# A change to a kernel

A Trainium2 kernel in Tile for eight cores. Each change is traced through the code before it is run; then its result is given, and at the end why.

## The inputs

From the reference program:

~~~python
D_MODEL = 1024
BATCH = 1
SEQ = 1024
DEPTH = 1
GRID_W = 64
N_META = 16
EPS = 1e-6
NA_HEADS = 8
NA_HEAD_DIM = 64
NA_WIDTH = NA_HEADS * NA_HEAD_DIM
NA_WIN_H = 8
NA_WIN_W = 16
HG_HEADS = 4
HG_DK = 128
HG_DV = 128
HG_KDIM = HG_HEADS * HG_DK
HG_VDIM = HG_HEADS * HG_DV
HG_CHUNK = 16
D_FF = 4 * D_MODEL
IN_SPLIT = (NA_WIDTH, NA_WIDTH, NA_WIDTH,
            HG_KDIM, HG_KDIM, HG_KDIM, HG_VDIM, HG_VDIM,
            D_MODEL, D_MODEL)
IN_COLS = sum(IN_SPLIT)
kernel_name = "hybrid_natten_hgrn2_griffin_block"
_drawn_inputs = setup_float32
def setup_float32(seed: int = 0) -> dict:
    key = jax.random.key(0)
    ks = jax.random.split(key, 14)
    f32 = jnp.float32
    nrm = lambda k, shape, s: jax.random.normal(k, shape, f32) * s
    return {
        "x": nrm(ks[0], (BATCH, SEQ, D_MODEL), 1.0),
        "meta_tokens": nrm(ks[1], (N_META, D_MODEL), 1.0),
        "w_in": nrm(ks[2], (DEPTH, D_MODEL, IN_COLS), D_MODEL ** -0.5),
        "w_na_out": nrm(ks[3], (DEPTH, NA_WIDTH, D_MODEL), NA_WIDTH ** -0.5),
        "w_hg_out": nrm(ks[4], (DEPTH, HG_VDIM, D_MODEL), HG_VDIM ** -0.5),
        "w_o": nrm(ks[5], (DEPTH, D_MODEL, D_MODEL), D_MODEL ** -0.5),
        "w_up": nrm(ks[6], (DEPTH, D_MODEL, D_FF), D_MODEL ** -0.5),
        "w_down": nrm(ks[7], (DEPTH, D_FF, D_MODEL), D_FF ** -0.5),
        "norm_mix": 1.0 + nrm(ks[8], (DEPTH, D_MODEL), 0.05),
        "norm_mlp": 1.0 + nrm(ks[9], (DEPTH, D_MODEL), 0.05),
        "norm_final": 1.0 + nrm(ks[10], (D_MODEL,), 0.05),
        "hg_norm": 1.0 + nrm(ks[11], (DEPTH, HG_VDIM), 0.05),
        "na_rpb": nrm(ks[12], (DEPTH, NA_HEADS, 2 * NA_WIN_H - 1, 2 * NA_WIN_W - 1), 0.1),
        "hg_lb_logits": nrm(ks[13], (2, DEPTH + 1, HG_KDIM), 0.5),
    }
def setup_float32(seed=0):
    import zlib
    import numpy as np
    out = dict(_drawn_inputs(seed))
    spreads = {}
    factors = {'hg_norm': 3.246, 'na_rpb': 8.0, 'hg_lb_logits': 3.418}
    for name, (base, spread) in spreads.items():
        noise = np.random.default_rng([zlib.crc32(name.encode()), seed]).standard_normal(out[name].shape)
        drawn = base * np.exp(spread * noise) if base else spread * noise
        out[name] = __import__('jax').numpy.asarray(drawn.astype(out[name].dtype))
    for name, factor in factors.items():
        out[name] = (out[name] * factor).astype(out[name].dtype)
    return out
def setup_inputs():
    return {k: jnp.asarray(v).astype(jnp.bfloat16) for k, v in setup_float32(0).items()}
~~~

## The kernel

This version passes the check below.

~~~python
import numpy as np
import ml_dtypes
import concourse.bass as bass
from concourse import mybir
from concourse.replica_groups import PhysicalAddress, get_dma_mask_from_physical, logical_to_physical_core_id
AF = mybir.ActivationFunctionType
OP = mybir.AluOpType
AX = mybir.AxisListType
BF = mybir.dt.bfloat16
F32 = mybir.dt.float32
U16 = mybir.dt.uint16
GROUPS = [list(range(8))]
EPS = 1e-6
NEG = -1e30
NSLAB = 11
KT_RANGE = [(0, 4), (0, 4), (0, 5), (1, 6), (2, 7), (3, 8), (4, 8), (4, 8)]
def input_shard_spec():
    return {}
def _tables():
    b = ml_dtypes.bfloat16
    eye = np.eye(128, dtype=np.float32)
    w = np.arange(64)[None, :, None]
    c = np.arange(64)[None, None, :]
    d = np.arange(31)[:, None, None]
    g = (w - c + 15 == d).astype(np.float32).reshape(31, 4096)
    jr = np.zeros((15, 17), np.float32)
    for j in range(15):
        jr[j, 1 + j] = 1
    small = np.zeros((2, 128, 78), np.float32)
    for a in range(2):
        for cc in range(64):
            st = min(max(cc - 8, 0), 48)
            for ww in range(64):
                if not (st <= ww < st + 16):
                    small[:, a * 64 + cc, ww] = NEG
        for j in range(10):
            if not (-4 <= (j - 4) - a <= 3):
                small[:, a * 64:(a + 1) * 64, 64 + j] = NEG
    p = np.arange(128)
    msk = np.zeros((2, 128, 6, 32), np.uint16)
    s = np.arange(128)[:, None] % 32
    t = np.arange(32)[None, :]
    for dr in range(2):
        small[dr, :, 74] = 1 - dr
        small[dr, :, 75] = (p // 32) % 2 == dr
        small[dr, :, 76] = (p // 64) % 2 == dr
        msk[dr, :, 0] = (s == t)
        for i, h in enumerate((1, 2, 4, 8, 16)):
            es, et = (s // h) % 2, (t // h) % 2
            msk[dr, :, 1 + i] = (s // (2 * h) == t // (2 * h)) & (es == dr) & (et == 1 - dr)
    return eye.astype(b), g.astype(b), jr.astype(b), small.astype(b), msk
def kernel(tc, ins, outs):
    nc = tc.nc
    out = outs[0]
    perm_np, g_np, jr_np, small_np, msk_np = _tables()
    permd = nc.inline_tensor(perm_np, name="c_perm")
    gd = nc.inline_tensor(g_np, name="c_g")
    jrd = nc.inline_tensor(jr_np, name="c_jr")
    smalld = nc.inline_tensor(small_np, name="c_small")
    mskd = nc.inline_tensor(msk_np, name="c_msk")
    pid = nc.partition_id()
    dirv = pid % 2
    hd = pid // 2
    x = ins["x"][0]
    w_in = ins["w_in"][0]
    wv = w_in.rearrange("(k p) f -> p k f", p=128)
    from contextlib import ExitStack
    with ExitStack() as es:
        es.enter_context(tc.manual_schedule())
        P1 = es.enter_context(tc.sbuf_pool(name="p1", bufs=1))
        slabs = es.enter_context(tc.sbuf_pool(name="slabs", bufs=NSLAB))
        ps = es.enter_context(tc.psum_pool(name="ps", bufs=2))
        PA = es.enter_context(tc.sbuf_pool(name="pa", bufs=1))
        early = ExitStack()
        P2 = early.enter_context(tc.sbuf_pool(name="p2", bufs=1))
        wk = early.enter_context(tc.sbuf_pool(name="wk", bufs=2))
        sm = P1
        def psum(shape, dt, tag, bufs):
            return ps.tile(shape, dt, tag=tag, name="ps_" + tag, bufs=bufs)
        def mm_t():
            return psum([128, 512], F32, "mm", 2)
        nhalf = P1.tile([128, 8], F32, name="nhalf")
        nc.gpsimd.memset(nhalf[:], -0.5)
        perm = P1.tile([128, 128], BF, name="perm")
        xo = P1.tile([128, 1024], BF, name="xo")
        nc.sync.dma_start(out=xo[:], in_=x[bass.ds(pid * 128, 128), :])
        wg = [None] * 5
        wgv = [wv[:, :, 3584 + 512 * j: 4096 + 512 * j] for j in range(5)]
        wg[0] = slabs.tile([128, 8, 512], BF, tag="slab", name="slab", bufs=NSLAB)
        nc.scalar.dma_start(out=wg[0][:, 0:2], in_=wgv[0][:, 0:2])
        aT = PA.tile([128, 8, 8, 128], BF, name="aT", tag="aT")
        aTd = aT[:].rearrange("p r k t -> p r (k t)")
        gather = ExitStack()
        cc = gather.enter_context(tc.collective(replica_groups=GROUPS, shared_outs=[aTd], sems=1))
        nc.sync.dma_start(out=perm[:], in_=permd[:, :])
        I_ = perm[:]
        dumm = P1.tile([128, 512], BF, name="dumm")
        nc.vector.memset(dumm[:], 0.0)
        warm = P1.tile([128, 1], F32, name="warm")
        nc.scalar.activation(warm[:], nhalf[:, 0:1], AF.Tanh)
        gl = P1.tile([18, 128], BF, name="gl")
        nc.scalar.dma_start(out=gl[0:8, :], in_=ins["norm_mix"][0].rearrange("(k p) -> k p", p=128))
        nc.scalar.dma_start(out=gl[8:16, :], in_=ins["norm_mlp"][0].rearrange("(k p) -> k p", p=128))
        nc.scalar.dma_start(
            out=gl[16:18, :], in_=ins["hg_lb_logits"][bass.ds(dirv, 1), :, bass.ds(hd * 128, 128)].rearrange("o l p -> (o l) p"))
        wp = mm_t()
        for i in range(8):
            nc.tensor.matmul(wp[:], lhsT=dumm[:, 0:128], rhs=dumm[:], start=True, stop=True)
        wz = P2.tile([128, 8, 128], BF, name="wz")
        wq = P2.tile([128, 8, 128], BF, name="wq")
        wvi = P2.tile([128, 8, 192], BF, name="wvi")
        wqk = P2.tile([128, 8, 128], BF, name="wqk")
        jr = P2.tile([15, 17], BF, name="jr")
        nc.sync.dma_start(out=jr[:], in_=jrd[:, :])
        G = P2.tile([31, 64, 64], BF, name="G", tag="G")
        rpb = P2.tile([15, 31], BF, name="rpb")
        nc.sync.dma_start(out=rpb[:], in_=ins["na_rpb"][0][bass.ds(pid, 1), :, :].rearrange("o p f -> p (o f)"))
        nc.sync.dma_start(out=G[:], in_=gd[:, :].rearrange("p (w c) -> p w c", c=64))
        nc.sync.dma_start(out=wg[0][:, 2:8], in_=wgv[0][:, 2:8])
        nc.sync.dma_start(out=wz[:], in_=wv[:, :, bass.ds(2048 + dirv * 512 + hd * 128, 128)])
        small = P1.tile([128, 78], BF, name="small")
        nc.sync.dma_start(out=small[:], in_=smalld[bass.ds(dirv, 1), :, :].rearrange("o p f -> p (o f)"))
        msk = P2.tile([128, 6, 32], U16, name="msk")
        nc.sync.dma_start(out=msk[:], in_=mskd[bass.ds(dirv, 1), :, :, :].rearrange("o p a b -> p (o a) b"))
        xm = P2.tile([16, 1024], BF, name="xm")
        nc.sync.dma_start(out=xm[:], in_=ins["meta_tokens"][:, :])
        def slab(src, shape):
            t = slabs.tile(shape, BF, tag="slab", name="slab", bufs=NSLAB)
            nc.sync.dma_start(out=t[:], in_=src)
            return t
        def wg_slab(j):
            wg[j] = slab(wgv[j], [128, 8, 512])
        D = P2.tile([128, 8, 32], BF, name="D")
        nc.gpsimd.memset(D[:], 0.0)
        VI = P2.tile([128, 8, 193], BF, name="VI")
        nc.gpsimd.memset(VI[:, :, 192:193], 1.0)
        VIm = P2.tile([16, 193], BF, name="VIm")
        nc.gpsimd.memset(VIm[:, 192:193], 1.0)
        glT = P1.tile([128, 18], F32, name="glT")
        gmix, gmlp, lg = glT[:, 0:8], glT[:, 8:16], glT[:, 16:18]
        aTo = P2.tile([128, 8, 128], BF, name="aTo")
        aTm = P2.tile([128, 8, 16], BF, name="aTm")
        def rstd_of(ms, n, parts, name):
            v = P1.tile([128, 4], F32, tag="ms", name="ms", bufs=4)
            r = P1.tile([128, 4], F32, tag="rs", name="rs", bufs=6)
            nc.gpsimd.tensor_scalar(out=v[:parts, :n], in0=ms, scalar1=EPS, scalar2=None, op0=OP.add)
            nc.gpsimd.tensor_tensor(out=r[:parts, :n], in0=v[:parts, :n], in1=nhalf[:parts, :n], op=OP.pow)
            return r
        def mean_sq(dst, src, parts, on_act):
            junk = wk.tile([128, 1024], BF, tag="junk%d" % on_act, name="junk", bufs=1)
            if on_act:
                nc.scalar.activation(junk[:parts, :], src, AF.Square, scale=1.0 / 32, accum_out=dst)
            else:
                nc.vector.scalar_tensor_tensor(out=junk[:parts, :], in0=src, scalar=1.0 / 1024, in1=src,
                                               op0=OP.mult, op1=OP.mult, accum_out=dst)
        ssqx = P2.tile([128, 9], F32, name="ssqx")
        def own_tokens():
            junk = wk.tile([128, 1024], BF, tag="junk1", name="junk", bufs=1)
            nc.scalar.activation(junk[:, 0:512], xo[:, 0:512], AF.Square, scale=1.0 / 32, accum_out=ssqx[:, 0:1])
            nc.vector.scalar_tensor_tensor(out=junk[:, 512:1024], in0=xo[:, 512:1024], scalar=1.0 / 1024, in1=xo[:, 512:1024],
                                           op0=OP.mult, op1=OP.mult, accum_out=ssqx[:, 1:2])
            v = P1.tile([128, 4], F32, tag="ms", name="ms", bufs=4)
            r = P1.tile([128, 4], F32, tag="rs", name="rs", bufs=6)
            nc.gpsimd.tensor_scalar(out=v[:, 0:1], in0=ssqx[:, 0:1], scalar1=ssqx[:, 1:2], scalar2=EPS, op0=OP.add, op1=OP.add)
            nc.gpsimd.tensor_tensor(out=r[:, 0:1], in0=v[:, 0:1], in1=nhalf[:, 0:1], op=OP.pow)
            tp0 = psum([128, 18], BF, "tp", 1)
            nc.tensor.transpose(tp0[:], gl[:], perm[:18, :18])
            nc.vector.tensor_copy(glT[:], tp0[:])
            bias_rows()
            xs = P2.tile([128, 1024], BF, name="xs")
            for hh in range(2):
                sl = slice(hh * 512, hh * 512 + 512)
                nc.vector.tensor_scalar(out=xs[:, sl], in0=xo[:, sl], scalar1=r[:, 0:1], scalar2=None, op0=OP.mult)
            tps = []
            for hh in range(2):
                tp = psum([128, 4, 128], BF, ("tp", "hg")[hh], 1)
                for k in range(4):
                    nc.tensor.transpose(tp[:, k, :], xs[:, (4 * hh + k) * 128:(4 * hh + k + 1) * 128], I_)
                tps.append(tp)
            nc.vector.tensor_tensor(out=aTo[:, 0:4, :], in0=tps[0][:], in1=gmix[:, 0:4].unsqueeze(2).to_broadcast([128, 4, 128]), op=OP.mult)
            for k in (6, 7):
                nc.scalar.activation(aTo[:, k, :], tps[1][:, k - 4, :], AF.Copy, scale=gmix[:, k:k + 1])
            nc.vector.tensor_tensor(out=aTo[:, 4:6, :], in0=tps[1][:, 0:2, :], in1=gmix[:, 4:6].unsqueeze(2).to_broadcast([128, 2, 128]), op=OP.mult)
        def x_meta_stat():
            mean_sq(ssqx[:16, 8:9], xm[:], 16, True)
            r = rstd_of(ssqx[:16, 8:9], 1, 16, "m")
            nc.vector.tensor_scalar(out=xm[:], in0=xm[:], scalar1=r[:16, 0:1], scalar2=None, op0=OP.mult)
        def gather_tokens():
            (recv,) = cc.sems
            inc = cc.remote_dma_broadcast_einops(aTd, aTo[:].rearrange("p k t -> p (k t)"), remote_sem=recv, repeat="R p f -> S p R f")
            nc.gpsimd.memset(wq[:, 0, 0:1], 0.0)
            x_meta_stat()
            cc.wait_inc(recv, inc, acquire=[aTd])
            gather.close()
        def x_meta():
            p = psum([128, 8, 16], BF, "tp", 1)
            for k in range(8):
                nc.tensor.transpose(p[:, k, :], xm[:, k * 128:(k + 1) * 128], perm[:16, :16])
            nc.vector.tensor_tensor(out=aTm[:], in0=p[:], in1=gmix.unsqueeze(2).to_broadcast([128, 8, 16]), op=OP.mult)
        a_c = P2.tile([128, 1], F32, name="a_c")
        na_c = P2.tile([128, 1], F32, name="na_c")
        oma = P2.tile([128, 1], F32, name="oma")
        dl = P2.tile([128, 1], F32, name="dl")
        def gate_consts():
            nc.vector.tensor_tensor(out=dl[:], in0=lg[:, 0:1], in1=lg[:, 1:2], op=OP.subtract)
            nc.scalar.activation(dl[:], dl[:], AF.Tanh, scale=0.5)
            nc.vector.tensor_scalar(out=a_c[:], in0=dl[:], scalar1=-0.25, scalar2=0.25, op0=OP.mult, op1=OP.add)
            nc.vector.tensor_scalar(out=na_c[:], in0=a_c[:], scalar1=-1.0, scalar2=None, op0=OP.mult)
            nc.vector.tensor_scalar(out=oma[:], in0=a_c[:], scalar1=-1.0, scalar2=1.0, op0=OP.mult, op1=OP.add)
        f = P2.tile([128, 1040], F32, name="f")
        K = P2.tile([128, 1040], BF, name="K")
        q2 = P2.tile([128, 1024], BF, name="q2")
        Q = P2.tile([128, 1024], BF, name="Q")
        qT = P2.tile([64, 1024], BF, name="qT")
        kT = P2.tile([64, 1040], BF, name="kT")
        def proj(p, w, g):
            for k in range(8):
                nc.tensor.matmul(p[:], lhsT=w[:, k, :], rhs=aT[:, 4 * g:4 * g + 4, k, :], start=(k == 0), stop=(k == 7))
        def zfk(p, c0, n):
            sl = slice(c0, c0 + n)
            th = wk.tile([128, 512], F32, tag="th", name="th", bufs=3)
            nc.scalar.activation(th[:, :n], p[:, :n], AF.Tanh, scale=0.5)
            nc.vector.tensor_scalar(out=f[:, sl], in0=th[:, :n], scalar1=a_c[:], scalar2=oma[:], op0=OP.mult, op1=OP.add)
            nc.gpsimd.tensor_scalar(out=K[:, sl], in0=th[:, :n], scalar1=na_c[:], scalar2=a_c[:], op0=OP.mult, op1=OP.add)
        def qfin(p, g):
            sl = slice(g * 512, g * 512 + 512)
            tq = wk.tile([128, 512], F32, tag="th", name="tq", bufs=3)
            nc.scalar.activation(tq[:], p[:], AF.Tanh, scale=0.5)
            nc.vector.scalar_tensor_tensor(out=q2[:, sl], in0=tq[:], scalar=1.0, in1=p[:], op0=OP.add, op1=OP.mult)
            nc.vector.tensor_tensor(out=Q[:, sl], in0=q2[:, sl], in1=f[:, sl], op=OP.mult)
        FQ = []
        def fill(us):
            while us > 0 and FQ:
                try:
                    us -= next(FQ[0])
                except StopIteration:
                    FQ.pop(0)
        def upto(n):
            while len(FQ) > n:
                fill(0.01)
        def zqk_meta():
            p = mm_t()
            for k in range(8):
                nc.tensor.matmul(p[:, 0:16], lhsT=wz[:, k, :], rhs=aTm[:, k, :], start=(k == 0), stop=(k == 7))
            for k in range(8):
                nc.tensor.matmul(p[:, 16:32], lhsT=wqk[:, k, :], rhs=aTm[:, k, :], start=(k == 0), stop=(k == 7))
            zfk(p, 1024, 16)
            nc.scalar.activation(kT[:, 1024:1040], p[64:128, 16:32], AF.Copy)
            yield 0.45
        def values(j):
            p = mm_t()
            for tt in range(2):
                for k in range(8):
                    nc.tensor.matmul(p[:, tt * 192:(tt + 1) * 192], lhsT=aT[:, 2 * j + tt, k, :],
                                     rhs=wvi[:, k, :], start=(k == 0), stop=(k == 7))
                    if tt * k < 7:
                        yield 0.1
            nc.scalar.activation(VI[:, 2 * j:2 * j + 2, 0:192], p[:, 0:384].rearrange("p (a b) -> p a b", a=2), AF.Copy)
            yield 0.1
        def values_meta():
            p = mm_t()
            for k in range(8):
                nc.tensor.matmul(p[:16, 0:192], lhsT=aTm[:, k, :], rhs=wvi[:, k, :], start=(k == 0), stop=(k == 7))
                if k < 7:
                    yield 0.1
            nc.scalar.activation(VIm[:, 0:192], p[:16, 0:192], AF.Copy)
            yield 0.1
        def qk(c0, n):
            p = mm_t()
            for k in range(8):
                nc.tensor.matmul(p[:, :n], lhsT=wqk[:, k, :],
                                 rhs=aT[:, c0 // 128:c0 // 128 + 4, k, :], start=(k == 0), stop=(k == 7))
                if k < 7:
                    yield n / 2000
            nc.scalar.activation(qT[:, c0:c0 + n], p[0:64, :n], AF.Copy, scale=0.125)
            nc.scalar.activation(kT[:, c0:c0 + n], p[64:128, :n], AF.Copy)
            yield n / 2000
        R = P2.tile([31, 17], BF, name="R")
        def bias_rows():
            p = psum([128, 512], F32, "hg", 1)
            nc.tensor.matmul(p[:31, 0:17], lhsT=rpb[:], rhs=jr[:], start=True, stop=True)
            nc.vector.tensor_copy(R[:], p[:31, 0:17])
        def bias_tables():
            tb = psum([128, 64, 16], F32, "S", 2)
            for w_ in range(64):
                for a in range(2):
                    nc.tensor.matmul(tb[64 * a:64 * a + 64, w_, :], lhsT=G[:, w_, :], rhs=R[:, 1 - a:17 - a], start=True, stop=True,
                                     skip_group_check=True)
                if w_ < 63:
                    yield 0.055
            nc.vector.tensor_tensor(out=T2[:], in0=tb[:].rearrange("p w m -> p m w"),
                                    in1=small[:, 0:64].unsqueeze(1).to_broadcast([128, 16, 64]), op=OP.add)
            nc.vector.tensor_tensor(out=T2i[:], in0=T2[:, 3:13, :], in1=small[:, 64:74].unsqueeze(2).to_broadcast([128, 10, 64]), op=OP.add)
            yield 0.02
        T2 = P2.tile([128, 16, 64], BF, name="T2")
        T2i = P2.tile([128, 10, 64], BF, name="T2i")
        fl = P2.tile([128, 3], F32, name="fl")
        src = dirv
        dst = dirv * (-1) + 1
        Fs = [f] + [P2.tile([128, 1024 >> (l + 1)], F32, name="F%d" % (l + 1)) for l in range(7)]
        tag = ("hg", "tp")
        def tree_ps(g, l, n):
            t = psum([128, 512], F32, tag[g], 1)[:, 0:4 * n] if l % 2 else psum([128, 1024], F32, "S", 2)[:, 0:4 * n]
            return t.rearrange("p (a b) -> p a b", a=4)
        def small_level(g, rhs, mi):
            pl = tree_ps(g, mi, 32)
            for c in range(4):
                for j in range(4):
                    o = g * 512 + c * 128 + 32 * j
                    nc.tensor.matmul(pl[32 * j:32 * j + 32, c, :], lhsT=K[:, o:o + 32], rhs=rhs[:, o:o + 32],
                                     start=True, stop=True, skip_group_check=True)
            return lambda: nc.vector.copy_predicated(D[:, 4 * g:4 * g + 4, :], msk[:, mi, :].unsqueeze(1).to_broadcast([128, 4, 32]), pl[:])
        def level(g, l):
            if l < 0:
                return small_level(g, q2, 0)()
            h = 1 << l
            n = 512 >> l
            cs = slice(4 * g, 4 * g + 4)
            post = None
            if h <= 16:
                post = small_level(g, Q, 1 + l)
            elif h == 32:
                for j in range(4):
                    nc.vector.tensor_copy(A[32 * j:32 * j + 32, cs, 32 * j:32 * j + 32], D[32 * j:32 * j + 32, cs, :])
                pl = tree_ps(g, 6, 32)
                for c in range(4):
                    for j in range(4):
                        o = g * 512 + c * 128
                        nc.tensor.matmul(pl[32 * j:32 * j + 32, c, :], lhsT=K[:, o + 32 * j:o + 32 * j + 32],
                                         rhs=Q[:, o + 32 * (j ^ 1):o + 32 * (j ^ 1) + 32], start=True, stop=True, skip_group_check=True)
                for j in range(4):
                    nc.scalar.activation(A[32 * j:32 * j + 32, cs, 32 * (j ^ 1):32 * (j ^ 1) + 32], pl[32 * j:32 * j + 32, :, :], AF.Copy,
                                         scale=fl[32 * j:32 * j + 32, 1:2])
            else:
                pl = tree_ps(g, 7, 64)
                for c in range(4):
                    for b in range(2):
                        o = g * 512 + c * 128
                        nc.tensor.matmul(pl[64 * b:64 * b + 64, c, :], lhsT=K[:, o + 64 * b:o + 64 * b + 64],
                                         rhs=Q[:, o + 64 * (1 - b):o + 64 * (1 - b) + 64], start=True, stop=True, skip_group_check=True)
                for b in range(2):
                    nc.scalar.activation(A[64 * b:64 * b + 64, cs, 64 * (1 - b):64 * (1 - b) + 64], pl[64 * b:64 * b + 64, :, :], AF.Copy,
                                         scale=fl[64 * b:64 * b + 64, 2:3])
            nb = 512 // (2 * h)
            sl = slice(g * 512, g * 512 + 512)
            qv = Q[:, sl].rearrange("p (b u h) -> p b u h", u=2, h=h)
            kv = K[:, sl].rearrange("p (b u h) -> p b u h", u=2, h=h)
            fv = Fs[l][:, g * n:g * n + n].rearrange("p (b u) -> p b u", u=2)
            def upd(eng, v, ui, fi):
                vu = v[:, :, bass.ds(ui, 1), :]
                eng.tensor_tensor(out=vu, in0=vu, in1=fv[:, :, bass.ds(fi, 1)].unsqueeze(3).to_broadcast([128, nb, 1, h]), op=OP.mult)
            upd(nc.gpsimd, kv, src, dst)
            upd(nc.vector, qv, dst, src)
            if post:
                post()
            nc.vector.tensor_tensor(out=Fs[l + 1][:, g * n // 2:g * n // 2 + n // 2], in0=fv[:, :, 0], in1=fv[:, :, 1], op=OP.mult)
        def meta_state():
            fm = P2.tile([128, 16], F32, name="fm")
            nc.gpsimd.tensor_copy(fm[:], f[:, 1024:1040])
            n = 16
            for l in range(4):
                h = 1 << l
                kv = K[:, 1024:1040].rearrange("p (b u h) -> p b u h", u=2, h=h)
                fv = fm[:, 0:n].rearrange("p (b u) -> p b u", u=2)
                nc.gpsimd.tensor_tensor(out=kv[:, :, 0, :], in0=kv[:, :, 0, :], in1=fv[:, :, 1:2].to_broadcast([128, n // 2, h]), op=OP.mult)
                if l < 3:
                    fn = P2.tile([128, n // 2], F32, name="fm%d" % l)
                    nc.gpsimd.tensor_tensor(out=fn[:], in0=fv[:, :, 0], in1=fv[:, :, 1], op=OP.mult)
                    fm = fn
                    n //= 2
        S = [P2.tile([128, 128], F32, name="S%d" % c, tag="Sst", bufs=3) for c in range(1)]
        KTm = P2.tile([16, 128], BF, name="KTm")
        def state0():
            tp = psum([128, 128], BF, "mm", 2)
            nc.tensor.transpose(tp[:16, :], K[:, 1024:1040], I_)
            nc.vector.tensor_copy(KTm[:], tp[:16, :])
            yield 0.1
        def state0b():
            p = mm_t()
            nc.tensor.matmul(p[:, 0:128], lhsT=KTm[:], rhs=VIm[:, 0:128], start=True, stop=True)
            nc.vector.tensor_scalar(out=S[0][:], in0=p[:, 0:128], scalar1=fl[:, 0:1], scalar2=None, op0=OP.mult)
            nc.scalar.activation(Sb[:, bass.ds(dirv * 7, 1), :], S[0][:].unsqueeze(1), AF.Copy)
            yield 0.1
        def kt(g):
            tp = psum([128, 4, 128], BF, "mm", 2)
            for c in range(4):
                nc.tensor.transpose(tp[:, c, :], K[:, g * 512 + c * 128:g * 512 + (c + 1) * 128], I_)
            nc.vector.tensor_copy(KT[:, 4 * g:4 * g + 4, :], tp[:])
            yield 0.3
        def states():
            pl = psum([128, 8, 128], F32, "S", 2)
            for c in range(8):
                nc.tensor.matmul(pl[:, c, :], lhsT=KT[:, c, :], rhs=VI[:, c, 0:128], start=True, stop=True, skip_group_check=True)
            for j in range(7):
                c = j + dirv * (7 - 2 * j)
                c1 = j + 1 + dirv * (5 - 2 * j)
                S.append(P2.tile([128, 128], F32, name="S%d" % (j + 1), tag="Sst", bufs=3))
                nc.vector.scalar_tensor_tensor(out=S[j + 1][:].unsqueeze(1), in0=S[j][:].unsqueeze(1), scalar=Fs[7][:, bass.ds(c, 1)],
                                               in1=pl[:, bass.ds(c, 1), :], op0=OP.mult, op1=OP.add)
                nc.scalar.activation(Sb[:, bass.ds(c1, 1), :], S[j + 1][:].unsqueeze(1), AF.Copy)
            yield 0.6
        shg = P1.tile([128, 8, 128], BF, name="shg")
        def scan_out(g):
            p = psum([128, 4, 128], F32, "mm", 2)
            for j in range(4):
                c = 4 * g + j
                nc.tensor.matmul(p[:, j, :], lhsT=A[:, c, :], rhs=VI[:, c, 0:128], start=True, stop=False, skip_group_check=True)
                nc.tensor.matmul(p[:, j, :], lhsT=Q[:, c * 128:(c + 1) * 128], rhs=Sb[:, c, :], start=False, stop=True, skip_group_check=True)
                if j < 3:
                    yield 0.14
            nc.vector.tensor_copy(shg[:, 4 * g:4 * g + 4, :], p[:])
            yield 0.14
        sna = P1.tile([128, 8, 64], BF, name="sna")
        at = {}
        def att_a(i):
            t0, t1 = KT_RANGE[i]
            nk = t1 - t0
            wkeys = nk * 128
            sp = psum([128, 1024], F32, "S", 2)
            qs = qT[:, i * 128:(i + 1) * 128]
            tbl = T2i if nk == 5 else T2
            m0 = 0 if nk == 5 else 2 * t0 - 2 * i + 7
            nc.tensor.matmul(sp[:, 0:512], lhsT=I_, rhs=tbl[:, m0:m0 + 8, :], start=True, stop=False, skip_group_check=True)
            nc.tensor.matmul(sp[:, 0:512], lhsT=qs, rhs=kT[:, t0 * 128:t0 * 128 + 512], start=False, stop=True, skip_group_check=True)
            if nk == 5:
                nc.tensor.matmul(sp[:, 512:640], lhsT=I_, rhs=tbl[:, 8:10, :], start=True, stop=False, skip_group_check=True)
                nc.tensor.matmul(sp[:, 512:640], lhsT=qs, rhs=kT[:, t0 * 128 + 512:t0 * 128 + 640], start=False, stop=True, skip_group_check=True)
            nc.tensor.matmul(sp[:, wkeys:wkeys + 16], lhsT=qs, rhs=kT[:, 1024:1040], start=(nk == 4), stop=True, skip_group_check=True)
            nmx = wk.tile([128, 1], F32, tag="nmx", name="nmx", bufs=3)
            nc.vector.tensor_reduce(out=nmx[:], in_=sp[:, 0:wkeys + 16], op=OP.max, axis=AX.X, negate=True)
            pe = wk.tile([128, 656], BF, tag="pe", name="pe", bufs=3)
            nc.scalar.activation(pe[:, 0:wkeys + 16], sp[:, 0:wkeys + 16], AF.Exp, bias=nmx[:])
            at[i] = pe
        def att_b(i):
            t0, t1 = KT_RANGE[i]
            nk = t1 - t0
            wkeys = nk * 128
            pe = at[i]
            bank = psum([128, 1024], BF, tag[i % 2], 1)
            tp = bank[:, 0:768].rearrange("p (a b) -> p a b", a=6)
            for j in range(nk):
                nc.tensor.transpose(tp[:, j, :], pe[:, j * 128:(j + 1) * 128], I_)
            nc.tensor.transpose(tp[:16, nk, :], pe[:, wkeys:wkeys + 16], I_)
            pT = wk.tile([128, 6, 128], BF, tag="pT", name="pT", bufs=2)
            nc.vector.tensor_copy(pT[:, 0:nk, :], tp[:, 0:nk, :])
            nc.scalar.activation(pT[:16, nk, :], tp[:16, nk, :], AF.Copy)
            at[i] = (pT, bank)
        def att_c(i):
            t0, t1 = KT_RANGE[i]
            nk = t1 - t0
            pT, bank = at[i]
            p = bank[:, 768:1024].bitcast(F32)
            for j in range(nk):
                nc.tensor.matmul(p[:, 0:65], lhsT=pT[:, j, :], rhs=VI[:, t0 + j, 128:193], start=(j == 0), stop=False, skip_group_check=True)
            nc.tensor.matmul(p[:, 0:65], lhsT=pT[:16, nk, :], rhs=VIm[:, 128:193], start=False, stop=True, skip_group_check=True)
            rc = wk.tile([128, 1], F32, tag="rc", name="rc", bufs=3)
            nc.vector.reciprocal(rc[:], p[:, 64:65])
            nc.vector.tensor_scalar(out=sna[:, i, :], in0=p[:, 0:64], scalar1=rc[:], scalar2=None, op0=OP.mult)
        Gg = P1.tile([128, 512], BF, name="Gg")
        g2 = P2.tile([128, 512], F32, name="g2")
        gt = P1.tile([128, 2048], BF, name="gt")
        def gate(j):
            p = mm_t()
            if j == 0:
                for k in range(8):
                    nc.tensor.matmul(p[:], lhsT=aTo[:, k, :], rhs=wg[j][:, k, :], start=(k == 0), stop=(k == 7))
                    if k < 7:
                        yield 0.26
                tg = wk.tile([128, 512], F32, tag="th", name="tg", bufs=3)
                nc.scalar.activation(tg[:], p[:], AF.Tanh, scale=0.5)
                nc.vector.scalar_tensor_tensor(out=g2[:], in0=tg[:], scalar=1.0, in1=p[:], op0=OP.add, op1=OP.mult)
            else:
                for q in range(4):
                    for k in range(8):
                        nc.tensor.matmul(p[:, q * 128:(q + 1) * 128], lhsT=wg[j][:, k, q * 128:(q + 1) * 128], rhs=aTo[:, k, :],
                                         start=(k == 0), stop=(k == 7))
                        if q * k < 21:
                            yield 0.066
                nc.scalar.activation(gt[:, (j - 1) * 512:j * 512], p[:], AF.Tanh, scale=0.5)
            yield 0.066
        rna = P1.tile([128, 8, 64], BF, name="rna")
        rhg = P1.tile([128, 8, 128], BF, name="rhg")
        def a2a(dst, src, behind=None):
            with tc.collective(replica_groups=GROUPS, shared_outs=[dst[:]], sems=1) as cc:
                (recv,) = cc.sems
                inc = cc.remote_dma_broadcast_einops(dst[:], src[:], remote_sem=recv, rearrange="R p S f -> S p R f")
                if behind is not None:
                    nc.gpsimd.memset(behind, 0.0)
                cc.wait_inc(recv, inc, acquire=[dst[:]])
        ons = []
        def recurrent():
            rv = rhg[:].rearrange("p (h d) f -> p d h f", d=2)
            po = wk.tile([128, 4, 128], F32, name="po", tag="po", bufs=1)
            nc.gpsimd.tensor_tensor(out=po[:], in0=rv[:, 0, :, :], in1=rv[:, 1, :, :], op=OP.add)
            return po
        def rec2(po):
            ogs = wk.tile([128, 4, 128], F32, name="ogs", tag="th", bufs=3)
            nc.scalar.activation(ogs[:], po[:], AF.Square)
            oG = wk.tile([128, 4, 128], F32, name="oG", tag="th", bufs=3)
            nc.vector.tensor_tensor(out=oG[:].rearrange("p h f -> p (h f)"), in0=po[:].rearrange("p h f -> p (h f)"), in1=Gg[:], op=OP.mult)
            return ogs, oG
        def rec3(ogs):
            ssq4 = P1.tile([128, 4], F32, name="ssq4")
            nc.vector.tensor_reduce(out=ssq4[:], in_=ogs[:], op=OP.add, axis=AX.X)
            v4 = P1.tile([128, 4], F32, name="v4")
            r4 = P1.tile([128, 4], F32, name="r4")
            nc.gpsimd.tensor_scalar(out=v4[:], in0=ssq4[:], scalar1=16.0 / 512, scalar2=16 * EPS, op0=OP.mult, op1=OP.add)
            nc.gpsimd.tensor_tensor(out=r4[:], in0=v4[:], in1=nhalf[:, 0:4], op=OP.pow)
            return r4
        def rec4(oG, r4):
            on = P2.tile([128, 4, 128], BF, name="on")
            nc.vector.tensor_tensor(out=on[:], in0=oG[:], in1=r4[:, 0:4].unsqueeze(2).to_broadcast([128, 4, 128]), op=OP.mult)
            ons.append(on)
        def recurrent2():
            on = ons[0]
            ohT = P2.tile([128, 4, 128], BF, name="ohT")
            tp = psum([128, 4, 128], BF, "mm", 2)
            for k in range(4):
                nc.tensor.transpose(tp[:, k, :], on[:, k, :], I_)
            nc.vector.tensor_copy(ohT[:], tp[:])
            return ohT
        def recurrent3(ohT):
            for hh in range(2):
                sl = slice(hh * 512, hh * 512 + 512)
                yh = mm_t()
                for q in range(4):
                    for k in range(4):
                        nc.tensor.matmul(yh[:, q * 128:(q + 1) * 128], lhsT=whg[:, k, (4 * hh + q) * 128:(4 * hh + q + 1) * 128],
                                         rhs=ohT[:, k, :], start=(k == 0), stop=(k == 3))
                        if q * k < 9:
                            yield 0.066
                nc.vector.scalar_tensor_tensor(out=m2[:, sl], in0=gt[:, 1024 + hh * 512:1536 + hh * 512], scalar=1.0, in1=yh[:],
                                               op0=OP.add, op1=OP.mult)
                yield 0.066
        m2 = P1.tile([128, 1024], F32, name="m2")
        xoT = P1.tile([128, 1024], BF, name="xoT")
        xTg = P1.tile([128, 1024], F32, name="xTg")
        gmh = P1.tile([128, 8], F32, name="gmh")
        def x_own_T():
            tp = psum([128, 8, 128], BF, "mm", 2)
            for k in range(8):
                nc.tensor.transpose(tp[:, k, :], xo[:, k * 128:(k + 1) * 128], I_)
                if k < 7:
                    yield 0.066
            nc.vector.tensor_copy(xoT[:], tp[:].rearrange("p a b -> p (a b)"))
            nc.gpsimd.tensor_tensor(out=xTg[:].rearrange("p (a b) -> p a b", a=8), in0=xoT[:].rearrange("p (a b) -> p a b", a=8),
                                    in1=gmlp.unsqueeze(2).to_broadcast([128, 8, 128]), op=OP.mult)
            nc.gpsimd.tensor_scalar(out=gmh[:], in0=gmlp, scalar1=0.5, scalar2=None, op0=OP.mult)
            yield 0.066
        def send_hg():
            w2n = w2[:, 1]
            a2a(rhg, shg, w2n[:, 0, 0:1])
            nc.sync.dma_start(out=w2n, in_=wuv[:, :, 2048:2560])
            wup.append(w2n)
            wup.extend(slab(wuv[:, :, 512 * j:512 * j + 512], [128, 8, 512]) for j in (5, 6))
            nc.gpsimd.tensor_tensor(out=Gg[:], in0=g2[:], in1=hgn[:], op=OP.mult)
            yield 0.01
        if True:
            FQ.append(bias_tables())
            own_tokens()
            gather_tokens()
            nc.gpsimd.tensor_copy(fl[:], small[:, 74:77])
            gate_consts()
        nc.sync.dma_start(out=wq[:], in_=wv[:, :, bass.ds(1536 + hd * 128, 128)])
        nc.sync.dma_start(out=wqk[:, :, 0:64], in_=wv[:, :, bass.ds(pid * 64, 64)])
        nc.sync.dma_start(out=wqk[:, :, 64:128], in_=wv[:, :, bass.ds(512 + pid * 64, 64)])
        nc.sync.dma_start(out=wvi[:, :, 0:128], in_=wv[:, :, bass.ds(3072 + hd * 128, 128)])
        nc.sync.dma_start(out=wvi[:, :, 128:192], in_=wv[:, :, bass.ds(1024 + pid * 64, 64)])
        hgn = P1.tile([128, 512], BF, name="hgn")
        nc.sync.dma_start(out=hgn[:], in_=ins["hg_norm"][0:1, :].to_broadcast([128, 512]))
        gfin = P1.tile([128, 1024], BF, name="gfin")
        nc.sync.dma_start(out=gfin[:], in_=ins["norm_final"][:].unsqueeze(0).to_broadcast([128, 1024]))
        wg_slab(3)
        wg_slab(4)
        whg = slab(ins["w_hg_out"][0].rearrange("(k p) f -> p k f", p=128), [128, 4, 1024])
        wg_slab(1)
        wg_slab(2)
        wna = slab(ins["w_na_out"][0].rearrange("(k p) f -> p k f", p=128), [128, 4, 1024])
        wov = ins["w_o"][0].rearrange("(k p) f -> p k f", p=128)
        wo = [slab(wov[:, 4 * j:4 * j + 4, :], [128, 4, 1024]) for j in range(2)]
        wuv = ins["w_up"][0].rearrange("(k p) f -> p k f", p=128)
        wup = [slab(wuv[:, :, 512 * j:512 * j + 512], [128, 8, 512]) for j in range(3)]
        upto(0)
        AKS = P2.tile([128, 3, 8, 128], BF, name="AKS", tag="G")
        A, KT, Sb = AKS[:, 0], AKS[:, 1], AKS[:, 2]
        FQ += [gate(0)]
        upto(0)
        x_meta()
        FQ += [x_own_T()]
        upto(0)
        pz = mm_t()
        proj(pz, wz, 0)
        zfk(pz, 0, 512)
        pq = mm_t()
        proj(pq, wq, 0)
        qfin(pq, 0)
        pz = mm_t()
        proj(pz, wz, 1)
        zfk(pz, 512, 512)
        level(0, -1)
        level(0, 0)
        pq = mm_t()
        proj(pq, wq, 1)
        level(0, 1)
        qfin(pq, 1)
        FQ += [qk(0, 512), qk(512, 512), zqk_meta(), values(0), values(1), values_meta(), values(2), state0(), values(3), state0b()]
        fill(0.8 if i < 5 else 0.6)
        level(0, 2)
        fill(0.5)
        level(1, -1)
        level(0, 3)
        fill(0.5)
        level(1, 0)
        for l in range(4, 7):
            fill(0.5)
            level(0, l)
            fill(0.5)
            level(1, l - 3)
        for l in range(4, 7):
            fill(0.9)
            level(1, l)
        meta_state()
        fill(0.9)
        upto(7)
        FQ += [kt(0), kt(1), states(), gate(3), scan_out(0), scan_out(1), send_hg(), gate(4), gate(1), gate(2)]
        rec = {}
        for i in range(10):
            if i < 8:
                att_a(i)
            if i == 8:
                FQ.append(recurrent3(recurrent2()))
            fill(0.8 if i < 5 else 0.6)
            if i == 5:
                rec["po"] = recurrent()
            if i == 6:
                rec["r4"] = rec3(rec["s"][0])
            if 0 < i < 9:
                att_b(i - 1)
                fill(0.8 if i < 5 else 0.6)
            if i == 5:
                rec["s"] = rec2(rec["po"])
            if i == 7:
                rec4(rec["s"][1], rec["r4"])
            if i > 1:
                if i == 2:
                    upto(11)
                    w2 = PA.tile([128, 2, 8, 512], BF, name="w2", tag="aT")
                    wup.append(w2[:, 0])
                    nc.sync.dma_start(out=w2[:, 0], in_=wuv[:, :, 1536:2048])
                att_c(i - 2)
        t = slabs.tile([128, 8, 512], BF, tag="slab", name="slab", bufs=NSLAB)
        a2a(rna, sna, t[:, 0, 0:1])
        nc.sync.dma_start(out=t[:], in_=wuv[:, :, 3584:4096])
        wup.append(t)
        fill(100)
        wp = mm_t()
        def dummies(n):
            for _ in range(n):
                nc.tensor.matmul(wp[:], lhsT=dumm[:, 0:128], rhs=dumm[:], start=True, stop=True)
        dummies(2)
        early.close()
        P3 = es.enter_context(tc.sbuf_pool(name="p3", bufs=1, reuse_waits="tile"))
        wk = P3
        wdv = ins["w_down"][0].rearrange("(k p) f -> p k f", p=128)
        wdn = []
        for j in range(3):
            t = P3.tile([128, 4, 1024], BF, name="wdn%d" % j)
            nc.sync.dma_start(out=t[:], in_=wdv[:, 4 * j:4 * j + 4, :])
            wdn.append(t)
        wdn += [slab(wdv[:, 4 * j:4 * j + 4, :], [128, 4, 1024]) for j in range(3, 8)]
        onT = P3.tile([128, 4, 128], BF, name="onT")
        pv = psum([128, 4, 128], BF, "tp", 1)
        for k in range(4):
            nc.tensor.transpose(pv[:, k, :], rna[:, 2 * k:2 * k + 2, :].rearrange("p a b -> p (a b)"), I_)
        nc.scalar.activation(onT[:], pv[:], AF.Copy)
        dummies(2)
        mixT = P3.tile([128, 1024], BF, name="mixT")
        for hh in range(2):
            yn = psum([128, 512], F32, ("tp", "hg")[hh], 1)
            for q in range(4):
                for k in range(4):
                    nc.tensor.matmul(yn[:, q * 128:(q + 1) * 128], lhsT=wna[:, k, (4 * hh + q) * 128:(4 * hh + q + 1) * 128],
                                     rhs=onT[:, k, :], start=(k == 0), stop=(k == 3))
            sls = [slice(hh * 512 + v * 256, hh * 512 + v * 256 + 256) for v in range(2)]
            m1s = [P3.tile([128, 256], F32, name="m1", tag="m1", bufs=4) for v in range(2)]
            for v in range(2):
                nc.vector.scalar_tensor_tensor(out=m1s[v][:], in0=gt[:, sls[v]], scalar=1.0, in1=yn[:, v * 256:v * 256 + 256], op0=OP.add, op1=OP.mult)
            nc.vector.tensor_tensor(out=mixT[:, sls[0]], in0=m1s[0][:], in1=m2[:, sls[0]], op=OP.add)
            nc.gpsimd.tensor_tensor(out=mixT[:, sls[1]], in0=m1s[1][:], in1=m2[:, sls[1]], op=OP.add)
        hps = [psum([128, 2, 4, 128], F32, "S", 2) for _ in range(2)]
        hp = [hps[c // 4][:, (c % 4) // 2, c % 2, :] for c in range(8)]
        mT = P3.tile([128, 8, 128], BF, name="mT")
        for kk in range(2):
            for c in range(8):
                for k in range(4 * kk, 4 * kk + 4):
                    nc.tensor.matmul(hp[c], lhsT=wo[kk][:, k % 4, c * 128:(c + 1) * 128], rhs=mixT[:, k * 128:(k + 1) * 128],
                                     start=(k == 0 and c % 2 == 0), stop=(k == 7), skip_group_check=True)
                if kk == 1 and c % 4 == 3:
                    for d in range(c - 3, c + 1):
                        nc.vector.scalar_tensor_tensor(out=mT[:, d, :], in0=hp[d], scalar=gmh[:, d:d + 1], in1=xTg[:, d * 128:(d + 1) * 128],
                                                       op0=OP.mult, op1=OP.add)
        h = P3.tile([128, 1024], BF, name="h")
        hT = P3.tile([128, 1024], BF, name="hT")
        u2 = P3.tile([128, 32, 128], BF, name="u2")
        hs = P3.tile([128, 1], F32, name="hs")
        r2 = P3.tile([128, 1], F32, name="r2")
        for j in range(8):
            p = mm_t()
            for k0 in ((0, 4) if j == 0 else (0,)):
                for q in range(4):
                    for k in range(k0, k0 + 4 if j == 0 else 8):
                        nc.tensor.matmul(p[:, q * 128:(q + 1) * 128], lhsT=wup[j][:, k, q * 128:(q + 1) * 128], rhs=mT[:, k, :],
                                         start=(k == 0 and (j > 0 or q == 0)), stop=(k == 7), skip_group_check=(j == 0))
            r = P3.tile([128, 512], F32, tag="relu", name="relu", bufs=2)
            nc.scalar.activation(r[:], p[:], AF.Relu)
            nc.vector.tensor_tensor(out=u2[:, 4 * j:4 * j + 4, :].rearrange("p a b -> p (a b)"), in0=r[:], in1=r[:], op=OP.mult)
            if j == 0:
                for b in range(4):
                    sl = slice(b * 256, b * 256 + 256)
                    nc.vector.scalar_tensor_tensor(out=hT[:, sl], in0=hps[b // 2][:, b % 2, 0:2, :].rearrange("p a b -> p (a b)"), scalar=0.5,
                                                   in1=xoT[:, sl], op0=OP.mult, op1=OP.add)
            if j == 2:
                tp = psum([128, 1024], BF, "tp", 1)
                for c in range(8):
                    nc.tensor.transpose(tp[:, c * 128:(c + 1) * 128], hT[:, c * 128:(c + 1) * 128], I_)
                junk = P3.tile([128, 1024], BF, tag="junk", name="junk", bufs=1)
                nc.scalar.activation(h[:], tp[:], AF.Copy)
                nc.scalar.activation(junk[:], h[:], AF.Square, scale=1.0 / 32, accum_out=hs[:])
        nc.vector.tensor_scalar(out=r2[:], in0=hs[:], scalar1=EPS, scalar2=None, op0=OP.add)
        nc.vector.reciprocal(r2[:], r2[:])
        every = P3.tile([128, 8, 1024], BF, name="every")
        rfs = P3.tile([128, 8], F32, name="rfs")
        nc.gpsimd.memset(every[:], 0.0)
        nc.gpsimd.memset(rfs[:], 0.0)
        hg = P3.tile([128, 1024], BF, name="hg")
        h2 = m2
        fs = P3.tile([128, 4], F32, name="fs")
        fv = P3.tile([128, 1], F32, name="fv")
        rf = P3.tile([128, 1], F32, name="rf")
        dps = [psum([128, 512], F32, "tp", 1), psum([128, 512], F32, "S", 2), psum([128, 512], F32, "S", 2)]
        pieces = [(0, 512), (512, 384), (896, 128)]
        with tc.collective(replica_groups=GROUPS, shared_outs=[every[:], rfs[:]], sems=5) as cc:
            def to_first(dst, src, sem, sent, most=16, late=()):
                for arm in tc.SwitchCoreId([mybir.EngineType.Pool]):
                    rank = arm.logical % 8
                    here = arm.logical - rank
                    def phys(r):
                        return logical_to_physical_core_id(here + r, node_id_4=arm.node_id_4, trn_type="TRN2")
                    def lanes(r):
                        m = get_dma_mask_from_physical(phys(r), phys(0))
                        kept = [b for b in range(16) if m >> b & 1][:most]
                        return sum(1 << b for b in kept)
                    if rank:
                        pa = PhysicalAddress.from_phys(phys(0), node_id=arm.node_id_4)
                        cc.remote_dma(dst(rank), src, remote_sem=sem, dma_engine_mask=lanes(rank), pid=pa.pnc, routing_id=pa.rid,
                                      local_sem=sent)
                        counts[arm].append(lanes(rank).bit_count())
                        if late:
                            cc.wait_inc(sent, sum(counts[arm]), acquire_for_writing=late, block_collective=True)
                    else:
                        cc.wait_entry_barrier(synchronizes=[dst(r) for r in range(1, 8)])
                        cc.wait_inc(sem, sum(lanes(r).bit_count() for r in range(1, 8)), acquire=[dst(r) for r in range(1, 8)])
            counts = [[] for _ in range(512)]
            for i, (c0, n) in enumerate(pieces):
                sl = slice(c0, c0 + n)
                dp = dps[i][:, 0:n]
                for j in range(8):
                    for q in range(4):
                        nc.tensor.matmul(dp, lhsT=u2[:, 4 * j + q, :], rhs=wdn[j][:, q, sl],
                                         start=(j == 0 and q == 0), stop=(j == 7 and q == 3))
                nc.vector.scalar_tensor_tensor(out=h2[:, sl], in0=dp, scalar=r2[:], in1=h[:, sl], op0=OP.mult, op1=OP.add)
                junk = P3.tile([128, 512], BF, tag="junk2", name="junk2", bufs=1)
                nc.scalar.activation(junk[:, 0:n], h2[:, sl], AF.Square, scale=1.0 / 32, accum_out=fs[:, i:i + 1])
                nc.vector.tensor_tensor(out=hg[:, sl], in0=h2[:, sl], in1=gfin[:, sl], op=OP.mult)
                if i == 1:
                    nc.vector.scalar_tensor_tensor(out=fs[:, 3:4], in0=fs[:, 0:1], scalar=EPS, in1=fs[:, 1:2], op0=OP.add, op1=OP.add)
                to_first(lambda r, sl=sl: every[:, r, sl], hg[:, sl], cc.sems[i], cc.sems[4])
            nc.vector.tensor_tensor(out=fv[:], in0=fs[:, 2:3], in1=fs[:, 3:4], op=OP.add)
            nc.gpsimd.tensor_tensor(out=rf[:], in0=fv[:], in1=nhalf[:, 0:1], op=OP.pow)
            to_first(lambda r: rfs[:, r:r + 1], rf[:], cc.sems[3], cc.sems[4], most=4, late=[hg[:], rf[:]])
        outv = out[0].rearrange("(r p) f -> p r f", p=128)
        fo = P3.tile([128, 1024], BF, name="fo")
        nc.vector.tensor_scalar(out=fo[:], in0=hg[:], scalar1=rf[:], scalar2=None, op0=OP.mult)
        nc.sync.dma_start(out=outv[:, 0], in_=fo[:])
        for r in range(1, 8):
            if r % 3 == 2:
                nc.scalar.activation(every[:, r], every[:, r], AF.Copy, scale=rfs[:, r:r + 1])
            else:
                nc.vector.tensor_scalar(out=every[:, r], in0=every[:, r], scalar1=rfs[:, r:r + 1], scalar2=None, op0=OP.mult)
            nc.sync.dma_start(out=outv[:, r], in_=every[:, r])
~~~

## The check

Each version is built for the chip and then run in the instruction-level simulator with its race detector on. The run must end, and the outputs must be finite and agree with the reference within bounds. A version can fail by a data race, a semaphore race, a deadlock, NaN or inf, wrong values, a read of memory that it has not written, or a refusal by the build. The simulator fills memory that was never written with NaN and refuses most reads of bytes that still belong to an earlier tile. Tile gives a tile its slot at its first write; tiles of one tag take their slots in the order in which the code first writes them, while other ready work may be reordered; a deadlock over slots is found when the kernel is built.

## Change 1, to the kernel above

~~~diff
--- before.py
+++ after.py
@@ -229,12 +229,20 @@
             nc.vector.scalar_tensor_tensor(out=q2[:, sl], in0=tq[:], scalar=1.0, in1=p[:], op0=OP.add, op1=OP.mult)
             nc.vector.tensor_tensor(out=Q[:, sl], in0=q2[:, sl], in1=f[:, sl], op=OP.mult)
         FQ = []
+        GQ = []
+        owed = [0.0]
         def fill(us):
-            while us > 0 and FQ:
+            while us > 0 and (FQ or GQ):
+                q = FQ if FQ and (owed[0] <= 0 or not GQ) else GQ
                 try:
-                    us -= next(FQ[0])
+                    c = next(q[0])
+                    us -= c
+                    if q is GQ:
+                        owed[0] -= c
                 except StopIteration:
-                    FQ.pop(0)
+                    q.pop(0)
+                    if q is FQ:
+                        owed[0] = 0.33
         def upto(n):
             while len(FQ) > n:
                 fill(0.01)
@@ -611,6 +619,7 @@
         level(0, 3)
         fill(0.5)
         level(1, 0)
+        GQ += [gate(3), gate(4), gate(1), gate(2)]
         for l in range(4, 7):
             fill(0.5)
             level(0, l)
@@ -622,7 +631,7 @@
         meta_state()
         fill(0.9)
         upto(7)
-        FQ += [kt(0), kt(1), states(), gate(3), scan_out(0), scan_out(1), send_hg(), gate(4), gate(1), gate(2)]
+        FQ += [kt(0), kt(1), states(), scan_out(0), scan_out(1), send_hg()]
         rec = {}
         for i in range(10):
             if i < 8:
@@ -643,7 +652,7 @@
                 rec4(rec["s"][1], rec["r4"])
             if i > 1:
                 if i == 2:
-                    upto(11)
+                    upto(7)
                     w2 = PA.tile([128, 2, 8, 512], BF, name="w2", tag="aT")
                     wup.append(w2[:, 0])
                     nc.sync.dma_start(out=w2[:, 0], in_=wuv[:, :, 1536:2048])
~~~

### Trace

**Step 1. The hunks.**
- `fill` and the new `GQ`, `owed`: two queues of generators. After a finished FQ item `owed[0]` becomes 0.33, and GQ runs until that is spent. The PSUM tag `mm` (2 slots) can now hold a half-done gate beside an FQ item.
- `GQ += [gate(3), gate(4), gate(1), gate(2)]` before the l = 4..6 loop: reads `aTo` and `wg[j]`, writes `gt`.
- The second FQ list loses its four gates: `kt(0), kt(1), states(), scan_out(0), scan_out(1), send_hg()`.
- `upto(11)` becomes `upto(7)` at i == 2, before `w2` (tag `aT`, one slot) is first written.

**Step 2. Do the early gates have their operands?**
`gate(3)` reads `wg[3]`, loaded by `wg_slab(3)`, and `aTo`, written in `own_tokens()`. Both are traced well before the GQ line. `gt` is in P1 and each gate writes its own 512 columns. The operands of the early gates are in place.

**Step 3. Two `mm` slots with a gate half done.**
From the first list, `qk(0,512)` has 8 yields of 0.256. The fills of 0.6, 0.5 and 0.5 (here `i` is 7, left by the warm-up loop) take 3, 2 and 2 of them. `owed[0]` is still 0.33 from the last pop, so the first fill of the l loop starts `gate(3)` in one slot and then takes the eighth; the pop comes in the second fill. `qk(512,512)` then takes the other slot. After it finishes, the gate advances about five matmuls and `zqk_meta` needs a slot while the gate still holds its own.

Can this lock? The tile of `qk(512,512)` is released by two ScalarE copies that depend on no later TensorE work. Allocation is from free slots at first write, so `zqk_meta` takes that slot. Each FQ generator opens only one `mm` tile, and GQ opens only one at a time. `level` uses `hg`, `tp` and `S`; `att_a` and `att_b` use `S`, `hg` and `tp`. Only a strict rotation would lock, and nothing printed shows one.

**Step 4. The `upto(7)` hunk.**
Before, 11 remaining meant `state0b` plus ten new items. Now 7 means `state0b` plus six. Either way `values(3)`, the last reader of `aT`, has been traced to its end before `w2` takes the slot. The gates read `aTo`, not `aT`, so no GQ item holds that slot. The number agrees with the new list. `send_hg` uses the name `w2`; it is last of the seven, so it cannot run before that point.

**Step 5. Is `gt` ready for `recurrent3`?**
A gate with j > 0 has 31 inner yields and one last one: 32 × 0.066 = 2.11. `recurrent3` is appended at i == 8 and reads columns 1024 to 2047, from `gate(3)` and `gate(4)`. By the end of the first fill of i = 1 `gate(3)` stands near 30 yields, and it finishes in the second. `gate(4)` has about 14 after `upto(7)` and gets its other 18 in i = 3 and the start of i = 4. It ends in i = 4, so these columns come in time. What is then left of these gates is drained by `fill(100)`, whose condition now includes GQ; `gate(1)` ends before it.

**Step 6. Is `rhg` written before `recurrent()` at i == 5?**
`recurrent()` reads `rhg` on GpSimd, directly after the first fill of i = 5. The only writer is `a2a(rhg, shg, ...)` inside `send_hg`. Its place is no longer fixed by a shorter wait: each FQ item ahead of it now costs an extra 0.33.

Count from i == 2. `upto(7)` ends by popping an item; that fixes FQ as `state0b, kt0, kt1, states, scan0, scan1, send_hg`, sets `owed` to 0.33, and the same `fill(0.01)` then runs one gate yield: `owed` 0.264. This start does not depend on the earlier rounding.
- i = 3, fill 0.8: gates 0.264, `state0b` 0.1, gates 0.33, `kt(0)` 0.3; budget spent.
- i = 3, after `att_b(2)`, fill 0.8: gates 0.33, `kt(1)` 0.3, gates 3 × 0.066; `owed` 0.132.
- i = 4, fill 0.8: gates 0.132, `states` 0.6, gates 2 × 0.066; `owed` 0.198.
- i = 4, second fill 0.8: gates 0.198, `scan_out(0)` 4 × 0.14, one gate yield; `owed` 0.264.
- i = 5, fill 0.6: gates 0.264, then `scan_out(1)` 3 × 0.14, which takes 0.336 to -0.084. The fill stops.

At this moment `scan_out(1)` still owes its last yield, the one with the copy into `shg`. Then would come 0.33 of gates, and only then `send_hg`.

The line that follows is `if i == 5: rec["po"] = recurrent()`. So `nc.gpsimd.tensor_tensor(out=po[:], in0=rv[:, 0, :, :], in1=rv[:, 1, :, :], op=OP.add)` is traced before any write of `rhg`.

**Step 7. Is the shortfall a rounding matter?**
About 0.14 + 0.33 is missing at that fill. A rounding residue in `owed` can move one 0.066 gate yield, and a residue in `us` one yield. Neither bridges 0.47. GQ is not empty to shorten the debt either: roughly 60 of its 128 yields are used.

Could the scheduler repair the order? A dependency is drawn from a read to earlier traced writes; a write traced later gives only a write-after-read edge. The `acquire=[dst[:]]` in `a2a` comes later in the code, so nothing makes the add wait for the arrival.

**Step 8. What that read sees.**
`rhg` is allocated as `rhg = P1.tile([128, 8, 128], BF, name="rhg")` and has no earlier write: no memset, no DMA. Its bytes are therefore never written, and the add reads all of them on every core.

**Step 9. The rest.**
`rec2` follows the second fill of i = 5: 0.14, pop, gates 0.33, then `send_hg` with 0.13 left. So `Gg` is written before `rec2`. The wrong order stops at `po`, which feeds `ogs` and `oG` and so the recurrent branch. Slab releases for `wup` 5 and 6 follow `gate(3)` and `gate(4)`, now both earlier than `send_hg`; no new wait arises there.

**Step 10. Weighing.**
The slot pressure on `mm` is a possible hang only under a rotation that the free-slot rule does not give. The misplaced `recurrent()` is certain on every schedule, since it is fixed in the traced order. The forecast is a read of memory never written, on `rhg`, with NaN as its consequence if the read itself were let through.

Verdict before the run: it reads memory that it has not written, or goes out of bounds (chance of passing: 5 in 100).

### Result

The version read memory that it had not written, or went out of bounds.

~~~text
concourse.bass_interp.WorkerFailure: Worker process crashed during simulation: 1 (exit code 1), 2 (exit code 1), 3 (exit code 1), 4 (exit code 1), 5 (exit code 1), 6 (exit code 1), 7 (exit code 1), 8 (exit code 1)
Worker 1 raised RuntimeError: Attempt to read data for sbuf tensor rhg_207 (id: 60) accessed memory that's uninitialized
(The other workers' errors are in this exception's `raised`, and on stderr.)
~~~

## Trying a fix

Step 6 found this fault: the uninitialized SBUF tensor `rhg_207` in worker 1's error is the `rhg` read by `recurrent()` at `i == 5`. The repair must trace `send_hg` first, so `upto(0)` goes directly before that call and keeps the interleaving of `GQ`.

~~~diff
--- before.py
+++ after.py
@@ -641,4 +641,5 @@
             fill(0.8 if i < 5 else 0.6)
             if i == 5:
+                upto(0)
                 rec["po"] = recurrent()
             if i == 6:
~~~

`upto(0)` ends `scan_out(1)` and `send_hg()` before the add, which then waits through `acquire=[dst[:]]`. FQ is empty afterwards, so at i == 8 `recurrent2` meets at most one open gate in the two `mm` slots; `gate(3)` and `gate(4)` are finished well before `recurrent3` (step 5). The slots of `wg[3]` and `wg[4]` are released for the new slabs. What remains is a second fault hidden behind the first; none shows in the count. Chance of passing: 90 in 100.

The patched version passed the check.

The run confirms that draining FQ before `recurrent()` is enough for the simulator; the patched version was not run on a chip. The patch cures the fault and keeps GQ. It gives up the budgeted overlap there: the rest of `scan_out(1)` and `send_hg` is traced before `att_b(4)`. By step 9's count, moving `recurrent()` behind the second fill of i = 5, before `rec2`, would also serve (not run).

## Why change 1 failed

Tile draws its dependencies from the accesses already traced, so a read is ordered only behind writes traced before it.

In the passing kernel the whole budget went to FQ, and of the gates only `gate(3)` stood in front of `send_hg`; by the same kind of count the exchange was traced in i = 4.

On a chip the add would read stale SBUF bytes without waiting for the peers' data, and wrong values would enter the recurrent branch (not run).

The trace in hindsight. The forecast was right, by the real cause. Step 6 decided it: its budget count recomputes exactly.

False in step 3: "Each FQ generator opens only one `mm` tile". `recurrent3` calls `mm_t()` twice, once per `hh`.

False in step 7: "roughly 60 of its 128 yields are used". The count is 75: 46 up to the end of `upto(7)`, 17 in i = 3, 8 in i = 4, 4 in i = 5. GQ is still not empty, so the conclusion holds.

The simulator's run shows that the build found no slot deadlock, which settles the doubt over `mm` in steps 3 and 10, and the patched version passed with the same two slots. No step rested on left-out lines; the free-slot argument of step 3 was partly a guess.

To carry over. When a change alters how a budgeted queue of generators is spent, recount the trip in which each producer is traced and compare it with every consumer pinned to a fixed trip number, here `recurrent()` at i == 5.
